# A change to a kernel

A Trainium2 kernel in Tile. Each change is traced through the code before it is run; then its result is given, and at the end why.

## The inputs

From the reference program:

~~~python
D_MODEL = 1024
BATCH = 1
SEQ = 512
DEPTH = 1
DEC_BATCH = 1
DEC_SEQ = 64
PAST_LEN = 512
CHUNK = 64
EPS = 1e-6
NEG_INF = -1e30
A_HEADS = 4
A_DK = 128
A_DV = 128
A_QK = A_HEADS * A_DK
A_WIDTH = A_HEADS * A_DV
A_CONV = 4
B_HEADS = 4
B_DQK = 64
B_DV = 2 * B_DQK
B_QK = B_HEADS * 2 * B_DQK
B_WIDTH = B_HEADS * B_DV
Q_BLOCK = 128
C_WINDOWS = (2, 4, 8, 16)
C_GROUPS = 4
C_GROUP_DIM = 128
C_WIDTH = C_GROUPS * C_GROUP_DIM
C_POOL_BUF = 15
MIX_WIDTH = A_WIDTH + B_WIDTH + C_WIDTH
IN_WIDTHS = (A_QK, A_QK, A_WIDTH, A_WIDTH, A_HEADS, A_HEADS, B_QK, B_QK, B_WIDTH, C_WIDTH)
IN_WIDTH = 2 * A_QK + 2 * A_WIDTH + 2 * A_HEADS + 2 * B_QK + B_WIDTH + C_WIDTH
D_FF = 2816
FFN_CONV = 3
kernel_name = 'hybrid_stream_deltanet_diffattn_pool_step'
_drawn_inputs = setup_inputs
def setup_inputs(seed: int = 0) -> dict:
    key = jax.random.key(seed)
    ks = jax.random.split(key, 32)
    f32 = jnp.float32
    def nrm(k, shape, s):
        return jax.random.normal(k, shape, f32) * s
    a_log = jnp.log(jax.random.uniform(ks[12], (DEPTH, A_HEADS), f32, 1.0, 16.0))
    dt = jax.random.uniform(ks[13], (DEPTH, A_HEADS), f32, 0.001, 0.1)
    return {
        'x_prompt': nrm(ks[0], (BATCH, SEQ, D_MODEL), 1.0),
        'x_sample': nrm(ks[1], (DEC_BATCH, DEC_SEQ, D_MODEL), 1.0),
        'state_delta': nrm(ks[2], (DEPTH, DEC_BATCH, A_HEADS, A_DK, A_DV), 0.5),
        'cache_qkv_conv': nrm(ks[3], (DEPTH, DEC_BATCH, A_CONV - 1, 3 * A_WIDTH), 1.0),
        'cache_k': nrm(ks[4], (DEPTH, DEC_BATCH, PAST_LEN, B_HEADS, 2 * B_DQK), 1.0),
        'cache_v': nrm(ks[5], (DEPTH, DEC_BATCH, PAST_LEN, B_HEADS, B_DV), 1.0),
        'cache_pool': nrm(ks[6], (DEPTH, DEC_BATCH, C_POOL_BUF, C_WIDTH), 1.0),
        'cache_ffn_conv': nrm(ks[7], (DEPTH, DEC_BATCH, FFN_CONV - 1, 2 * D_FF), 1.0),
        'norm_mix': 1.0 + nrm(ks[8], (DEPTH, D_MODEL), 0.05),
        'w_in': nrm(ks[9], (DEPTH, D_MODEL, IN_WIDTH), D_MODEL ** -0.5),
        'a_conv_w': nrm(ks[10], (DEPTH, A_CONV, 3 * A_WIDTH), A_CONV ** -0.5),
        'a_conv_b': nrm(ks[11], (DEPTH, 3 * A_WIDTH), 0.02),
        'a_log': a_log,
        'a_dt_bias': jnp.log(jnp.expm1(dt)),
        'a_norm': 1.0 + nrm(ks[14], (DEPTH, A_DV), 0.05),
        'b_lambda': nrm(ks[15], (DEPTH, 4, B_DQK), 0.1),
        'b_norm': 1.0 + nrm(ks[16], (DEPTH, B_DV), 0.05),
        'c_w': nrm(ks[17], (DEPTH, C_GROUPS, C_GROUP_DIM, C_GROUP_DIM), C_GROUP_DIM ** -0.5),
        'c_scale': 1.0 + nrm(ks[18], (DEPTH, C_WIDTH), 0.1),
        'w_out': nrm(ks[19], (DEPTH, MIX_WIDTH, D_MODEL), MIX_WIDTH ** -0.5),
        'norm_ffn': 1.0 + nrm(ks[20], (DEPTH, D_MODEL), 0.05),
        'ffn_up': nrm(ks[21], (DEPTH, D_MODEL, 2 * D_FF), D_MODEL ** -0.5),
        'ffn_conv_w': nrm(ks[22], (DEPTH, FFN_CONV, 2 * D_FF), FFN_CONV ** -0.5),
        'ffn_conv_b': nrm(ks[23], (DEPTH, 2 * D_FF), 0.02),
        'ffn_down': nrm(ks[24], (DEPTH, D_FF, D_MODEL), D_FF ** -0.5),
        'norm_final': 1.0 + nrm(ks[25], (D_MODEL,), 0.05),
    }
def setup_inputs(seed=0):
    import zlib
    import numpy as np
    out = dict(_drawn_inputs(seed))
    spreads = {}
    factors = {'a_norm': 3.858, 'b_norm': 2.747, 'ffn_conv_b': 4.554, 'cache_pool': 2.718}
    for name, (base, spread) in spreads.items():
        noise = np.random.default_rng([zlib.crc32(name.encode()), seed]).standard_normal(out[name].shape)
        drawn = base * np.exp(spread * noise) if base else spread * noise
        out[name] = jnp.asarray(drawn.astype(out[name].dtype))
    for name, factor in factors.items():
        out[name] = (out[name] * factor).astype(out[name].dtype)
    return out
~~~

## The kernel

This version passes the check below. Parts that the changes do not touch are left out, as marked.

~~~python
from contextlib import ExitStack, contextmanager
import numpy as np
import concourse.bass as bass
import concourse.tile as tile
from concourse import mybir
from concourse._compat import with_exitstack
F32 = mybir.dt.float32
F32R = mybir.dt.float32r
AF = mybir.ActivationFunctionType
ALU = mybir.AluOpType
AX = mybir.AxisListType
P = 128
D = 1024
KT = D // P
NP = 512
NS = 64
T = NP + NS
GAP = 3
SO = NP + GAP
TP = SO + P
CUT = 256
WARM = 12
PARTS = (slice(0, CUT), slice(CUT, T))
O0 = 512 - CUT
O1 = O0 + T
EPS = 1e-6
HEADS = 4
DFF = 2816
FT = DFF // P
NEG = -1e30
LAM_INIT = 0.8 - 0.6
WINDOWS = (2, 4, 8, 16)
PARAMS = (
# ... lines 34 to 38 left out
    ident = np.eye(P, dtype=np.float32)
# ... lines 40 to 50 left out
def hybrid_step(ctx: ExitStack, tc: tile.TileContext, I, O):
    nc = tc.nc
    PSUM = bass.MemoryType.PSUM
    const = ctx.enter_context(tc.tile_pool(name="const", bufs=1))
    wp = ctx.enter_context(tc.tile_pool(name="weights", bufs=2))
    act = ctx.enter_context(tc.tile_pool(name="act", bufs=1))
    dram = ctx.enter_context(tc.tile_pool(name="scratch", bufs=1, space=bass.MemoryType.DRAM))
    psg = ctx.enter_context(tc.tile_pool(name="psg", bufs=2, space=PSUM))
    psm = ctx.enter_context(tc.tile_pool(name="psm", bufs=4, space=PSUM))
# ... lines 60 to 62 left out
    def ordered(ins, ns):
        tc.keep_in_program_order(ins)
        clock[0] += ns
    def mm(out, lhsT, rhs, start=True, stop=True):
        n = 1
        for d in rhs.shape[1:]:
            n *= d
        ordered(nc.tensor.matmul(out, lhsT=lhsT, rhs=rhs, start=start, stop=stop),
                n / 2.4 if rhs.dtype == F32R else max(54, n / 0.6))
    def transpose(out, in_, identity):
        ordered(nc.tensor.transpose(out=out, in_=in_, identity=identity), 107)
    def spawn(gen, delay=0):
        active.append([clock[0] + delay, gen])
    def advance():
        while True:
            due = [c for c in active if c[0] <= clock[0]]
            if not due:
                return
            c = min(due, key=lambda c: c[0])
            try:
                wait = next(c[1])
                c[0] = clock[0] + wait
            except StopIteration:
                active.remove(c)
    def skip():
        clock[0] = max(clock[0], min(c[0] for c in active))
        advance()
    def drive(stream):
        for blocked in stream:
            if blocked:
                skip()
            else:
                advance()
    def after(flag):
        while flag not in done:
            yield True
    def until(test):
        while not test():
            yield 300
    def bank(name="m"):
        return psm.tile([P, 512], F32, name="m")
    NSLOT = 8
    def act_tile():
        return act.tile([P, T], F32R, name="a", bufs=NSLOT)
# ... lines 107 to 127 left out
    left = [len(list(weight_sources())) - 2]
# ... lines 129 to 131 left out
    def fetch_weight():
        raw = wp.tile([P, 8, P], F32, name="w_raw")
        src = next(sources)
        kt = src.shape[1]
        nc.sync.dma_start(raw[:, :kt], src)
        return raw[:, :kt]
    def split_weight(raw):
        kt = raw.shape[1]
        hi = wp.tile([P, 8, P], F32R, name="w_hi")
        lo = wp.tile([P, 8, P], F32R, name="w_lo")
        nc.scalar.copy(hi[:, :kt], raw)
        last_split[0] = nc.vector.tensor_sub(lo[:, :kt], raw, hi[:, :kt].bitcast(F32)).ins
        return [(hi[:, k], lo[:, k]) for k in range(kt)]
    def load_weight():
        if left[0]:
            left[0] -= 1
            loaded.append(split_weight(pending.pop() if pending else fetch_weight()))
            if left[0] > 4:
                pending.append(fetch_weight())
    def weights():
        if not loaded:
            load_weight()
        ws = loaded.pop(0)
        load_weight()
        return ws
    def gemm(xs):
        ps = psg.tile([P, 1024], F32, name="g")
# ... lines 159 to 170 left out
    def accumulate(ps, ws, xs, start, stop):
        for k, ((wh, wl), (xh, xl)) in enumerate(zip(ws, xs)):
            for i, (w, x) in enumerate(((wh, xh), (wh, xl), (wl, xh))):
                for r in PARTS:
                    mm(ps[:, O0:O1][:, r], w, x[:, r], start=start and k + i == 0,
                       stop=stop and k == len(ws) - 1 and i == 2)
                yield False
    def gemm_part(ps, ws, xs, k, r):
        (wh, wl), (xh, xl) = ws[k], xs[k]
        for i, (w, x) in enumerate(((wh, xh), (wh, xl), (wl, xh))):
            mm(ps[:, O0:O1][:, r], w, x[:, r], start=k + i == 0, stop=k == KT - 1 and i == 2)
    def over_tokens(out, r5, pool, stacked=None):
        dg = []
        for c in range(5):
            n = P if c < 4 else NS
            dg.append(pool.tile([P, P], F32, name="dg", bufs=5))
# ... lines 187 to 199 left out
    cst = const.tile([P, 4 * P + 64 + 8 + 64], F32, name="cst")
    ones = const.tile([P, P], F32, name="ones")
    par = const.tile([P, 512], F32, name="par")
    epst = const.tile([P, 20], F32, name="mhalf")
    nc.vector.memset(ones, 1.0)
    nc.vector.memset(epst, -0.5)
    ident, tri, strict, mneg = (cst[:, j * P:(j + 1) * P] for j in range(4))
# ... lines 207 to 214 left out
    def col(nm, i):
        return par[:, off[nm] + i:off[nm] + i + 1]
    def rsqrt(out, x, bias=0.0):
        if bias:
            nc.gpsimd.tensor_scalar_add(out, x, bias)
            x = out
        nc.gpsimd.tensor_tensor(out, x, epst[:x.shape[0], :x.shape[1]], op=ALU.pow)
    x1_d = dram.tile([P, KT, T], F32, name="x1_d")
    x2_d = dram.tile([P, KT, T], F32, name="x2_d")
    def wide_pair():
        return [act.tile([P, KT, T], F32R, name="wide", bufs=2) for _ in range(2)]
# ... lines 226 to 228 left out
    ab = abstack.enter_context(tc.tile_pool(name="ab", bufs=1, side="right", reuse_waits="tile"))
    wab = ab.tile([P, KT, P], F32R, name="wab")
    nc.gpsimd.memset(wab.bitcast(F32), 0.0)
    vec = ab.tile([P, 264], F32, name="vec")
    wab_raw = ab.tile([P, KT, 8], F32, name="wab_raw")
    startstack = ExitStack()
    sp = startstack.enter_context(tc.tile_pool(name="start", bufs=1, side="right", reuse_waits="tile"))
    xs = [sp.tile([P, 2, T], F32, name=f"x{j}") for j in range(KT // 2)]
    raws = []
    def load_first(queue, parts):
        for w in range(2):
            if len(raws) <= w:
                raws.append((wp.tile([P, 8, P], F32, name="w_raw"), next(sources)))
            raw, src = raws[w]
            queue.dma_start(raw[:, parts], src[:, parts])
# ... lines 244 to 255 left out
    pg = psg.tile([P, 1024], F32, name="g")
    def keep_warm(n):
        for _ in range(n):
            mm(pg[:, 512:640], ones, ones)
    keep_warm(WARM)
    rstd1 = const.tile([P, T], F32, name="rstd1")
    r5 = const.tile([P, 5], F32, name="r5")
    nc.vector.memset(r5, 1.0)
    qscale = const.tile([P, 5], F32, name="qscale")
    qneg = const.tile([P, 5], F32, name="qneg")
    last_lo = [None]
    def token_sums(sq, r5):
        pss = bank()
        for c in range(5):
            n = P if c < 4 else NS
            mm(pss[:n, c:c + 1], sq[:, c * P:c * P + n], ones[:, 0:1])
        nc.vector.tensor_scalar(r5[:, :4], pss[:, :4], 1.0 / D, EPS, op0=ALU.mult, op1=ALU.add)
        nc.vector.tensor_scalar(r5[:NS, 4:5], pss[:NS, 4:5], 1.0 / D, EPS, op0=ALU.mult, op1=ALU.add)
        rsqrt(r5, r5)
    def first_products():
        his = [wp.tile([P, 8, P], F32R, name="w_hi") for _ in range(2)]
        los = [wp.tile([P, 8, P], F32R, name="w_lo") for _ in range(2)]
        def split_first(w, r):
            tc.keep_in_program_order(nc.scalar.copy(his[w][:, r], raws[w][0][:, r]))
            nc.vector.tensor_sub(los[w][:, r], raws[w][0][:, r], his[w][:, r].bitcast(F32))
        def scaled_rows(k):
            x = xs[k // 2][:, k % 2]
            hi, lo = hmix[k]
            tc.keep_in_program_order(nc.scalar.activation(hi, x, AF.Identity, scale=col("norm_mix", k)))
            last_lo[0] = nc.vector.scalar_tensor_tensor(lo, x, col("norm_mix", k), hi.bitcast(F32),
                                                        op0=ALU.mult, op1=ALU.subtract).ins
        def products(w, k):
            hi, lo = hmix[k]
            for i, (a, b) in enumerate(((his, hi), (los, hi), (his, lo))):
                for r in PARTS:
                    mm(ps[w][:, O0:O1][:, r], a[w][:, k], b[:, r], start=k + i == 0, stop=k == KT - 1 and i == 2)
        ps = [psg.tile([P, 1024], F32, name="g") for _ in range(2)]
        total = sp.tile([P, T], F32, name="total")
        def add_squares(j):
            sq = sp.tile([P, 2, T], F32, name="sq", bufs=2)
            tc.keep_in_program_order(nc.scalar.activation(sq.rearrange("p k t -> p (k t)"),
                                                          xs[j].rearrange("p k t -> p (k t)"), AF.Square))
            if j == 0:
                nc.vector.tensor_add(total, sq[:, 0], sq[:, 1])
            else:
                for k in range(2):
                    nc.vector.tensor_add(total, total, sq[:, k])
# ... lines 303 to 330 left out
        spawn(scales(total, decay_rows(ab_ps)), 600)
    def scales(total, abT):
        token_sums(total, r5)
        yield 300
        chain = decays(abT)
        wait = next(chain)
        spawn(chain, wait)
        scale = over_tokens(rstd1, r5, sp, qscale[:, 4:5])
        next(scale)
# ... lines 340 to 348 left out
    def finish_start():
        yield from until(lambda: "decays" in done)
        startstack.close()
        abstack.close()
        done.add("start")
    oq = off["a_conv_w"]
    ah = const.tile([P, 60], F32, name="ah")
    ahw = ah[:, :48].rearrange("p (j t) -> p j t", j=4)
    fw = par[:, off["ffn_conv_w"]:][:, :132].rearrange("p (j t) -> p j t", j=3)
    fcor = const.tile([P, 2 * FT, 2], F32, name="fcor")
    def conv_history():
        cache = par[:, off["cache_ffn_conv"]:][:, :88].rearrange("p (j t) -> p j t", j=2)
        tmp = const.tile([P, 2 * FT], F32, name="fcor_t")
        nc.vector.tensor_mul(fcor[:, :, 0], cache[:, 0], fw[:, 0])
        nc.vector.tensor_mul(tmp, cache[:, 1], fw[:, 1])
        nc.vector.tensor_add(fcor[:, :, 0], fcor[:, :, 0], tmp)
        nc.vector.tensor_mul(fcor[:, :, 1], cache[:, 1], fw[:, 0])
    an_h = const.tile([P, 1], F32, name="an_h")
    bn_s = const.tile([P, 1], F32, name="bn_s")
    mixed = {}
    early, early_ps = [], []
    gt = const.tile([P, 5, HEADS], F32, name="gt")
    eb1 = const.tile([P, 5, HEADS], F32, name="eb1")
    dec = const.tile([P, 3, 5, HEADS], F32, name="dec")
    lam = const.tile([P, 4], F32, name="lam")
    coef = const.tile([P, 1], F32, name="coef")
    ngam = const.tile([P, 5, HEADS], F32, name="ngam")
    gsum = const.tile([P, 5, HEADS], F32, name="gsum")
    gsum_d = dram.tile([20, P], F32, name="gsum_d")
    gam, tail, last = dec[:, 0], dec[:, 1], dec[:, 2]
    nlam = lam[:, 3:4]
# ... lines 380 to 382 left out
    def decay_products():
        nc.vector.tensor_copy(wab[:, :, 0:8], wab_raw)
        nc.vector.tensor_sub(wab[:, :, 32:40], wab_raw, wab[:, :, 0:8].bitcast(F32))
        return [bank() for _ in PARTS]
    def decay_products_of(ps, ks):
        for k in ks:
            for i in range(2):
                for q, r in zip(ps, PARTS):
                    mm(q[:, :r.stop - r.start], wab[:, k], hmix[k][i][:, r],
                       start=k + i == 0, stop=k == KT - 1 and i == 1)
    def decay_rows(ps):
        abT = ab.tile([40, TP], F32, name="abT")
        nc.vector.memset(abT[:, T:], 0.0)
        for q, r in zip(ps, PARTS):
            nc.scalar.copy(abT[:, r], q[:40, :r.stop - r.start])
        return abT
    def lambdas():
        lprod = ab.tile([P, 2, 64], F32, name="lprod")
# ... lines 401 to 413 left out
    def decays(abT):
# ... lines 415 to 417 left out
        abt = ab.tile([P, 5, 8], F32, name="abt")
        nc.vector.tensor_mul(abt, pt[:, :40].rearrange("p (c e) -> p c e", c=5),
                             r5.unsqueeze(2).broadcast_to([P, 5, 8]))
        y = ab.tile([P, 5, HEADS], F32, name="y")
# ... lines 422 to 425 left out
        t1 = ab.tile([P, 5, HEADS], F32, name="t1")
        t2 = ab.tile([P, 5, HEADS], F32, name="t2")
        z = ab.tile([P, 5, HEADS], F32, name="z")
        z2 = ab.tile([P, 5, HEADS], F32, name="z2")
# ... lines 430 to 441 left out
        ea = ab.tile([P, HEADS], F32, name="ea")
# ... lines 443 to 456 left out
        grow = ab.tile([20, P], F32, name="grow")
# ... lines 458 to 461 left out
    cout = const.tile([P, 2, 3, 12], F32, name="cout")
    with ExitStack() as ctx2:
        dp = ctx2.enter_context(tc.tile_pool(name="proj", bufs=1, reuse_waits="tile"))
        L = 15 + NP + 15 + NS
        def kq_tile():
            return dp.tile([P, 2, TP], F32, name="kq", bufs=6)
        def v_tile():
            return dp.tile([P, TP], F32, name="vT", bufs=3)
        def wide_tmp():
            return dp.tile([P, L], F32, name="tmp", bufs=3)
        kq, vT = {}, {}
        blk_d = dram.tile([80, 1024], F32, name="blk")
        inv_d = dram.tile([80, 1024], F32, name="inv")
        hist = par[:, off["cache_qkv_conv"]:][:, :36].rearrange("p (j t) -> p j t", j=3)
        def conv_rows(t, dst, ps, scaled=True):
# ... lines 477 to 490 left out
            def finish():
                for to, _, by in parts:
                    nc.vector.tensor_mul(to, to, by)
                return conv_taps(t, dst, u)
            unscaled.append(finish)
        def conv_taps(t, dst, u):
            n = SO + NS
            c = dst[:, :n]
            nc.scalar.activation(c, u[:, GAP:], AF.Identity, scale=ahw[:, 3, t:t + 1], bias=ah[:, 48 + t:49 + t])
            for j in (2, 1, 0):
                tap = nc.vector.scalar_tensor_tensor(c, u[:, j:j + n], ahw[:, j, t:t + 1], c, op0=ALU.mult, op1=ALU.add)
            nc.gpsimd.tensor_copy(cout[:, 0, :, t], u[:, NP:NP + 3])
            nc.gpsimd.tensor_copy(cout[:, 1, :, t], u[:, n:n + 3])
            e = u[:, :n]
            nc.scalar.activation(e, c, AF.Tanh)
            nc.vector.scalar_tensor_tensor(c, e, 1.0, c, op0=ALU.add, op1=ALU.mult)
            return tap.ins
# ... lines 508 to 510 left out
        def front(h):
            kT, qT = kq[h][:, 0], kq[h][:, 1]
            st = dq.tile([P, 2, 5], F32, name="st", bufs=4)
            kt = dq.tile([P, 5, P], F32, name="kt", bufs=4)
            vs = dq.tile([P, 5, P], F32, name="vs", bufs=4)
            p5 = bank()
            def tokens(src, ps, i):
                parts = []
                for c in range(5):
                    x = ps[:, c * P:(c + 1) * P] if c < 4 else p5[:, i * P:(i + 1) * P]
                    transpose(x, src[:, starts[c]:starts[c] + P], ident)
                    parts.append(x)
                return parts
            sums = dq.tile([P, 5, P], F32, name="XT", bufs=4)
# ... lines 525 to 533 left out
            root = dq.tile([P, 5], F32, name="root", bufs=2)
            rsqrt(root, st[:, 0])
            nc.vector.tensor_mul(root, root, st[:, 0])
            w = dq.tile([P, 5], F32, name="w", bufs=2)
            nc.vector.tensor_mul(w, st[:, 0], eb1[:, :, h])
            nc.vector.reciprocal(w, w)
            wt = dq.tile([P, 5], F32, name="wt", bufs=2)
# ... lines 541 to 546 left out
            U = dq.tile([P, 5, 2, P], F32, name="U", bufs=4)
            nc.gpsimd.memset(U[:, 4, :, NS:], 0.0)
            for c in range(5):
# ... lines 550 to 554 left out
                Dm = dq.tile([P, P], F32, name="tq", bufs=2)[:, :n]
# ... lines 556 to 590 left out
        def gates():
            yield from until(lambda: "inverted" in done)
            for h in range(HEADS):
                yield from until(lambda: h in zs)
                e = wide_tmp()[:, :T]
                nc.scalar.activation(e, zs[h], AF.Tanh, scale=0.5)
                with tc.issue_after(last_inv[0]):
                    nc.vector.scalar_tensor_tensor(zs[h], e, 1.0, zs[h], op0=ALU.add, op1=ALU.mult)
                yield 1380
            done.add("gates")
        def levels(pair, inv):
            def neg(out, x):
                nc.scalar.activation(out, x, AF.Copy, scale=-1.0)
            lo, hi = slice(0, 32), slice(32, 64)
            lo2, hi2 = slice(64, 96), slice(96, 128)
            for j, f in enumerate(pair):
                Xc = f["Xc"] = dq.tile([P, 5, 32], F32, name="Xc", bufs=2)
                XTc = dq.tile([P, 5, 32], F32, name="XTc")
                XT = f["T"] = dq.tile([P, 5, P], F32, name="XT", bufs=4)
                X64 = f["X64"] = dq.tile([P, 4, 64], F32, name="X64", bufs=2)
# ... lines 611 to 620 left out
            for f in pair:
# ... lines 622 to 627 left out
                Y = f["Y"] = dq.tile([P, 5, 32], F32, name="Y", bufs=2)
# ... lines 629 to 631 left out
            for f in pair:
                XT, Y = f["T"], f["Y"]
# ... lines 634 to 650 left out
            for f in pair:
                XT = f["T"]
# ... lines 653 to 656 left out
        def scan(c):
            n = P if c < 4 else NS
            heads = [fs[h] for h in range(HEADS)]
            for f in heads:
                if c == 4:
                    f["o"] = f["K"]
                    f["sso"] = dq.tile([P, 5], F32, name="sso", bufs=4)
                    nc.vector.memset(f["sso"], 0.0)
                    S = dq.tile([P, P], F32, name="S", bufs=8)
# ... lines 666 to 671 left out
            for f in heads:
# ... lines 673 to 675 left out
                else:
                    mm(f["pa"][:n, 0:P], kq[f["h"]][:, 0, starts[c]:starts[c] + n], f["S"])
                    f["R"] = dq.tile([P, P], F32, name="R", bufs=4)
# ... lines 679 to 681 left out
            for f in heads:
                mm(f["pa"][:n, P:2 * P], f["T"][:n, c, :n], f["R"][:n])
                f["e"] = dq.tile([P, P], F32, name="e", bufs=4)
# ... lines 685 to 690 left out
            for f in heads:
                mm(f["pa"][:, 2 * P:3 * P], f["kt"][:n, c], f["e"][:n])
                Sn = dq.tile([P, P], F32, name="S", bufs=8)
# ... lines 694 to 696 left out
                    nc.vector.scalar_tensor_tensor(Sn, f["S"], last[:, c, f["h"]:f["h"] + 1],
                                                   f["pa"][:, 2 * P:3 * P], op0=ALU.mult, op1=ALU.add)
# ... lines 699 to 701 left out
            for f in heads:
# ... lines 703 to 705 left out
                else:
                    tq = dq.tile([P, P], F32, name="tq", bufs=2)
                    nc.scalar.activation(tq[:n], f["pa"][:n, 0:P], AF.Copy, scale=gam[:n, c, f["h"]:f["h"] + 1])
                    nc.vector.tensor_add(oraw[:n, c], tq[:n], f["pa"][:n, 3 * P:4 * P])
                tq = dq.tile([P, P], F32, name="tq", bufs=2)
# ... lines 711 to 717 left out
        def delta_out(f):
# ... lines 719 to 721 left out
            sc = dq.tile([P, 5], F32, name="osc", bufs=2)
# ... lines 723 to 753 left out
        pout = const.tile([P, 2, 15, 4], F32, name="pout")
        pooled = []
        def pool_rows(g):
            ps = yield from gemm(hmix)
            xp = dp.tile([P, L], F32, name="xp", bufs=4)
            nc.gpsimd.memset(xp[:, :15], 0.0)
            nc.gpsimd.tensor_copy(xp[:, 15 + NP:30 + NP],
                                  par[:, off["cache_pool"]:][:, :60].rearrange("p (i g) -> p i g", g=4)[:, :, g])
            nc.vector.tensor_mul(xp[:, 15:15 + NP], ps[:, O0:O0 + NP], rstd1[:, :NP])
            nc.vector.tensor_mul(xp[:, 30 + NP:], ps[:, O0 + NP:O1], rstd1[:, NP:])
            nc.gpsimd.tensor_copy(pout[:, 0, :, g], xp[:, NP:NP + 15])
            nc.gpsimd.tensor_copy(pout[:, 1, :, g], xp[:, L - 15:])
            pooled.append(xp)
        def windows():
            yield from until(lambda: "gates" in done)
            for g in range(4):
                yield from until(lambda: g < len(pooled))
                xp = pooled[g]
                win = WINDOWS[g]
# ... lines 773 to 780 left out
                fix = dp.tile([P, 16], F32, name="fix", bufs=2)
                f = slice(15, 14 + win)
                nc.vector.tensor_mul(fix[:, :win - 1], src[:, f], invc[:, g, :win - 1])
                nc.vector.tensor_sub(xp[:, f], fix[:, :win - 1], xp[:, f])
                for r in (slice(14 + win, 15 + NP), slice(30 + NP, L)):
                    nc.vector.scalar_tensor_tensor(xp[:, r], src[:, r], 1.0 / win, xp[:, r],
                                                   op0=ALU.mult, op1=ALU.subtract)
                yield 1000
            nc.sync.dma_start(O["pool"], pout)
            cw = pools["cw"] = wide_tmp()[:, :512].rearrange("p (g d) -> p g d", g=4)
            nc.sync.dma_start(cw, I["c_w"])
            done.add("windows")
        aq = {}
        def attn_proj(h):
# ... lines 795 to 799 left out
            for i in range(3):
                if i == 2:
                    if h == 3:
                        yield from after("values0")
                    dst.append(v_tile())
                ps = yield from gemm(hmix)
                if i == 0:
                    nc.vector.tensor_mul(dst[i][:, :T], ps[:, O0:O1], rstd1)
                else:
                    nc.scalar.copy(dst[i][:, :T], ps[:, O0:O1])
            aq[h] = dst
        astack = ExitStack()
        def attention():
            ap = astack.enter_context(tc.tile_pool(name="attn", bufs=2, reuse_waits="tile"))
            pools["attn"] = ap
            flight = [0]
            def value_rows(srcT, h):
                pp, p5 = bank(), bank()
                for c in range(5):
                    n = P if c < 4 else NS
                    transpose(pp[:, c * P:(c + 1) * P] if c < 4 else p5[:NS, :P], srcT[:, c * P:c * P + n], ident)
                sb = ap.tile([P, 5, P], F32, name="v_out", bufs=3)
                nc.vector.tensor_mul(sb[:, :4], pp.rearrange("p (c d) -> p c d", c=4),
                                     r5[:, :4].unsqueeze(2).broadcast_to([P, 4, P]))
                nc.vector.tensor_scalar_mul(sb[:NS, 4], p5[:NS, :P], r5[:NS, 4:5])
                nc.sync.dma_start(O["p_v"][h], sb[:, :4])
                nc.sync.dma_start(O["s_v"][h], sb[:NS, 4])
                return sb
            def cached(h):
                ckT = ap.tile([P, NP], F32, name="ckT")
                nc.sync.dma_start(ckT, I["cache_k"][h])
                cv = ap.tile([P, 4, P], F32, name="cv", bufs=3)
                nc.sync.dma_start(cv, I["cache_v"][h])
                return ckT, cv
            def scores_sample(a):
                qT, kT, ckT = a["qT"], a["kT"], a["ckT"]
                pm, pn = bank(), bank()
                for m in range(2):
                    r = slice(64 * m, 64 * m + 64)
                    mm(pm[r], qT[r, NP:T], ckT[r])
                    mm(pn[r, :NS], qT[r, NP:T], kT[r, NP:T])
                mx = ap.tile([P, 4], F32, name="mx")
                nc.vector.reduce_max(mx[:, 0:1], pm, axis=AX.X)
                nc.vector.reduce_max(mx[:, 1:2], pn[:, :NS], axis=AX.X)
                nc.vector.tensor_max(mx[:, 0:1], mx[:, 0:1], mx[:, 1:2])
                nc.vector.tensor_mul(mx[:, 0:1], mx[:, 0:1], qneg[:, 4:5])
                pr = ap.tile([P, T], F32, name="pr")
                nc.scalar.activation(pr[:, :NP], pm, AF.Exp, scale=qscale[:, 4:5], bias=mx[:, 0:1], accum_out=mx[:, 2:3])
                nc.scalar.activation(pr[:, NP:], pn[:, :NS], AF.Exp, scale=qscale[:, 4:5], bias=mx[:, 0:1],
                                     accum_out=mx[:, 3:4])
                nc.vector.tensor_add(mx[:, 2:3], mx[:, 2:3], mx[:, 3:4])
                nc.vector.reciprocal(mx[:, 2:3], mx[:, 2:3])
                nc.vector.tensor_mul(mx[:, 2:3], mx[:, 2:3], coef)
                ew = ap.tile([P, 64], F32, name="ew")
                nc.vector.tensor_scalar_mul(ew, stack2, mx[:, 2:3])
                return pr, ew
            def values_sample(a, pr, ew):
                pw = bank()
                for c in range(5):
                    n = P if c < 4 else NS
                    mm(pw[:n, c * 64:(c + 1) * 64], pr[:, c * P:c * P + n], ew)
                wt = ap.tile([P, 5, 64], F32, name="wts")
                nc.scalar.copy(wt[:, :4], pw[:, :256].rearrange("p (c q) -> p c q", c=4))
                nc.scalar.copy(wt[:NS, 4], pw[:NS, 256:320])
                yield 2400
                po = pw
                for c in range(5):
                    n = P if c < 4 else NS
                    mm(po[:NS, :P], wt[:n, c], a["cv"][:, c] if c < 4 else a["v"][:NS, 4], start=c == 0, stop=c == 4)
                nc.vector.tensor_copy(a["o"][:NS, 4], po[:NS, :P])
                junk = ap.tile([P, P], F32, name="junk")
                nc.scalar.activation(junk[:NS], a["o"][:NS, 4], AF.Square, accum_out=a["ss"][:NS, 4:5])
                a["left"] -= 1
                flight[0] -= 1
            def scores(a, j):
                nk = (j + 1) * P
                st = ap.tile([P, 4], F32, name="stat", bufs=4)
                pr = []
                maps = [bank()[:, :nk], bank()[:, :nk]]
                for m in range(2):
                    r = slice(64 * m, 64 * m + 64)
                    mm(maps[m], a["qT"][r, j * P:(j + 1) * P], a["kT"][r, :nk])
                for m in range(2):
                    nc.vector.memset(maps[m][:64, nk - 64:], NEG)
                    nc.vector.reduce_max(st[:, m:m + 1], maps[m], axis=AX.X)
                nc.vector.tensor_scalar_mul(st[:, :2], st[:, :2], qneg[:, j:j + 1])
                for m in range(2):
                    p_m = ap.tile([P, NP], F32, name=f"p{m}", bufs=3)
                    nc.scalar.activation(p_m[:, :nk], maps[m], AF.Exp, scale=qscale[:, j:j + 1], bias=st[:, m:m + 1],
                                         accum_out=st[:, 2 + m:3 + m])
                    pr.append(p_m)
                nc.vector.tensor_copy(a["l1"][:, j:j + 1], st[:, 2:3])
                nc.vector.reciprocal(st[:, 3:4], st[:, 3:4])
                nc.vector.scalar_tensor_tensor(st[:, 3:4], st[:, 3:4], nlam, st[:, 2:3], op0=ALU.mult, op1=ALU.mult)
                nc.vector.scalar_tensor_tensor(pr[0][:, :nk], pr[1][:, :nk], st[:, 3:4], pr[0][:, :nk],
                                               op0=ALU.mult, op1=ALU.add)
                return pr[0]
            def values(a, j, pr):
                nk = (j + 1) * P
                pw = bank()
                for c in range(j + 1):
                    transpose(pw[:, c * P:(c + 1) * P], pr[:, c * P:(c + 1) * P], ident)
                wt = ap.tile([P, NP], F32, name="wt")
                nc.scalar.copy(wt[:, :nk], pw[:, :nk])
                yield 400 + nk
                po = pw
                for c in range(j + 1):
                    mm(po[:, :P], wt[:, c * P:(c + 1) * P], a["v"][:, c], start=c == 0, stop=c == j)
                nc.vector.tensor_copy(a["o"][:, j], po[:, :P])
                junk = ap.tile([P, P], F32, name="junk")
                nc.scalar.activation(junk, a["o"][:, j], AF.Square, accum_out=a["ss"][:, j:j + 1])
                a["left"] -= 1
                flight[0] -= 1
            def attn_out(a):
                yield from until(lambda: a["left"] == 0 and "pooled" in done)
                h, oatt, l1s, sso = a["h"], a["o"], a["l1"], a["ss"]
                nc.vector.tensor_mul(l1s, l1s, l1s)
                nc.vector.tensor_scalar_mul(l1s, l1s, EPS)
                nc.vector.scalar_tensor_tensor(sso, sso, 1.0 / P, l1s, op0=ALU.mult, op1=ALU.add)
                sc = ap.tile([P, 5], F32, name="osc")
                rsqrt(sc, sso)
                for c in range(5):
                    n = P if c < 4 else NS
                    nc.vector.tensor_scalar_mul(oatt[:n, c], oatt[:n, c], sc[:n, c:c + 1])
                yield 3500
                pp, p5 = bank(), bank()
                for c in range(5):
                    n = P if c < 4 else NS
                    transpose(pp[:, c * P:(c + 1) * P] if c < 4 else p5[:, :n], oatt[:n, c], ident[:n, :n])
                hi, lo = mixed[4 + h]
                for ps, x, y in ((pp, 0, NP), (p5[:, :NS], NP, T)):
                    nc.scalar.activation(hi[:, x:y], ps, AF.Identity, scale=bn_s)
                    nc.vector.scalar_tensor_tensor(lo[:, x:y], ps, bn_s, hi[:, x:y].bitcast(F32),
                                                   op0=ALU.mult, op1=ALU.subtract)
                done.add(f"out{h}")
            nxt = cached(0)
            yield 3000
            for h in range(HEADS):
                yield from until(lambda: h in aq)
                ckT, cv = nxt
                kT, qT, vf = aq[h]
                nc.sync.dma_start(O["k"][h], kT[:, :T])
                if h < HEADS - 1:
                    nxt = cached(h + 1)
                v = value_rows(vf, h)
                done.add(f"values{h}")
                yield 920
                a = dict(h=h, qT=qT, kT=kT, v=v, cv=cv, ckT=ckT, left=5)
                a["o"] = ap.tile([P, 5, P], F32, name="oatt", bufs=4)
                a["l1"] = ap.tile([P, 5], F32, name="l1s", bufs=4)
                a["ss"] = ap.tile([P, 5], F32, name="sso", bufs=4)
                nc.vector.memset(a["ss"], 0.0)
                nc.vector.memset(a["l1"], 1.0)
                flight[0] += 1
                spawn(values_sample(a, *scores_sample(a)), 6600)
                yield 1500
                for j in (3, 2, 1, 0):
                    yield from until(lambda: flight[0] < 3)
                    flight[0] += 1
                    spawn(values(a, j, scores(a, j)), 2800 + (j + 1) * 450)
                    yield 2700 + (j + 1) * 300
                spawn(attn_out(a), 0)
        zs, fs, pools = {}, {}, {}
        def own_weight(src):
            raw = wp.tile([P, 8, P], F32, name="w_raw")[:, :4]
            nc.sync.dma_start(raw, src)
            hi, lo = (act_tile()[:, :512].rearrange("p (k m) -> p k m", m=P) for _ in range(2))
            nc.scalar.copy(hi, raw)
            nc.vector.tensor_sub(lo, raw, hi.bitcast(F32))
            return [(hi[:, k], lo[:, k]) for k in range(4)]
        def projections():
            nonlocal dq
            for h in range(HEADS):
                kq[h], vT[h] = kq_tile(), v_tile()
                first = first_products() if h == 0 else None
                for i, t in enumerate((4 + h, h, 8 + h)):
                    early_rows = h == 0 and i < 2
                    ps = next(first) if early_rows else (yield from gemm(hmix))
                    if not early_rows:
                        yield from after("scaled")
                    conv_rows(t, vT[h] if i == 2 else kq[h][:, i], ps, not early_rows)
                    if h == 0 and i == 1:
                        next(first, None)
                        spawn(finish_start(), 3000)
                    if h == 1 and i == 0:
                        yield from after("start")
                        dq = dstack.enter_context(tc.tile_pool(name="delta", bufs=1, reuse_waits="tile"))
                        spawn(front(0), 3500)
                if h:
                    spawn(front(h), 6500)
            spawn(gates(), 0)
            spawn(windows(), 0)
            for h in range(HEADS):
                ps = yield from gemm(hmix)
# ... lines 994 to 1010 left out
            for m in range(KT):
                if m == 0:
                    ws, ps = weights(), psg.tile([P, 1024], F32, name="g")
                    for g in range(4):
                        hi, lo = mixed[8 + g]
                        pc = psg.tile([P, 1024], F32, name="g")
                        for r, x in ((slice(0, CUT), 15), (slice(CUT, NP), 15), (slice(NP, T), 30)):
                            mm(pc[:, O0:O1][:, r], pools["cw"][:, g], pooled[g][:, x + r.start:x + r.stop])
                        nc.scalar.activation(hi, pc[:, O0:O1], AF.Identity, scale=col("c_scale", g))
                        nc.vector.scalar_tensor_tensor(lo, pc[:, O0:O1], col("c_scale", g), hi.bitcast(F32),
                                                       op0=ALU.mult, op1=ALU.subtract)
                        yield False
                        r = slice(2 * g, 2 * g + 2)
                        yield from accumulate(ps, ws[r], [mixed[i] for i in order[r]], g == 0, g == 3)
                    done.add("pooled")
                else:
                    ps = yield from gemm([mixed[i] for i in order])
                xr = pools["attn"].tile([P, T], F32, name="xr")
# ... lines 1029 to 1031 left out
                if m in (4, 5):
                    early.append(own_weight(w_out[m - 4, :, 8:]))
            yield from after("out2")
            for m in range(2):
                early_ps.append(psg.tile([P, 1024], F32, name="g"))
# ... lines 1037 to 1041 left out
    with tc.tile_pool(name="ffn", bufs=1, reuse_waits="tile") as fp:
        h2, hid = [], []
        rstd = fp.tile([P, T], F32, name="rstd")
        fout = fp.tile([P, 2, 2, 2 * FT], F32, name="fout")
        fstack = ExitStack()
        def wide_slot(i):
            return fp.tile([P, T], F32R, name=f"w{i}")
        def token_scale(squares):
            yield 2500
            sq = squares[0]
            for x in squares[1:]:
                nc.vector.tensor_add(sq, sq, x)
            yield 2550
            r5 = fp.tile([P, 5], F32, name="r5")
            nc.vector.memset(r5, 1.0)
            token_sums(sq, r5)
            yield from over_tokens(rstd, r5, fp)
            done.add("rstd")
        def token_rows(m, xr, chunks):
            pp, p5 = bank(), bank() if 4 in chunks else None
            where = {c: (pp[:, c * P:(c + 1) * P], P) if c < 4 else (p5[:NS, :P], NS) for c in chunks}
            for c, (src, n) in where.items():
                transpose(src, xr[:, c * P:c * P + n], ident)
            for c, (src, n) in where.items():
                junk = op["fin"].tile([P, P], F32, name="junk", bufs=2)
                nc.scalar.activation(junk[:n], src, AF.Square, scale=D ** -0.5, accum_out=op["part"][:n, c, m:m + 1])
                nc.vector.tensor_mul(op["yt"][c][m // 4][:n, (m % 4) * P:(m % 4 + 1) * P], src,
                                     op["nf"][:n, m * P:(m + 1) * P])
            return
            yield
        def end_rows(xr):
            nf, part = op["nf"][:, (KT - 1) * P:], op["part"]
            src = [bank()[:, :P] for _ in range(2)]
            for c in range(2):
                transpose(src[c], xr[:, c * P:(c + 1) * P], ident)
            for c in range(2):
                junk = op["fin"].tile([P, P], F32, name="junk", bufs=2)
                nc.scalar.activation(junk, src[c], AF.Square, scale=D ** -0.5, accum_out=part[:, c, KT - 1:])
                nc.vector.tensor_mul(op["yt"][1 - c][1][:, 384:], src[1 - c], nf)
            for c in range(2):
                y0, y1 = op["yt"][c]
                ssf = op["fin"].tile([P, 2], F32, name="ssf", bufs=2)
                nc.vector.tensor_add(ssf[:, 0:1], part[:, c, KT - 1:], op["sums"][:, c:c + 1])
# ... lines 1085 to 1095 left out
        def last_rows(xr, chunks):
            yield from token_rows(KT - 1, xr, chunks)
            part = op["part"]
            for c in chunks:
                n = P if c < 4 else NS
                yt = op["yt"][c]
                ssf = op["fin"].tile([P, 2], F32, name="ssf", bufs=2)
                nc.vector.tensor_add(ssf[:n, 0:1], part[:n, c, KT - 1:], op["sums"][:n, c:c + 1])
# ... lines 1104 to 1109 left out
        def last_weights():
            tags = [("t", 16)] * 6 + [("u", 2)] * 2 + [("c", 3)] * 2 + [("s", 2)] * 2
            ws = []
            for a in range(0, FT, 8):
                kt = min(8, FT - a)
                raw = wp.tile([P, 8, P], F32, name="w_raw")
                nc.sync.dma_start(raw[:, :kt], I["ffn_down"][KT - 1, :, a:a + kt])
                for b in range(0, kt, 4):
                    n = min(4, kt - b)
                    hi, lo = (fp.tile([P, T], F32R, name=nm, bufs=bufs)[:, :n * P].rearrange("p (k m) -> p k m", m=P)
# ... lines 1120 to 1125 left out
        def feed_forward():
            squares = []
            for m in range(KT):
# ... lines 1129 to 1137 left out
                hi = fp.tile([P, T], F32R, name="t", bufs=16)
                lo = fp.tile([P, T], F32R, name="t", bufs=16)
# ... lines 1140 to 1146 left out
            def conv(t, ps):
                u = fp.tile([P, T], F32, name="u", bufs=2)
                nc.vector.tensor_mul(u, ps[:, O0:O1], rstd)
                c = fp.tile([P, T], F32, name="c", bufs=3)
# ... lines 1151 to 1161 left out
            for f in range(FT):
# ... lines 1163 to 1172 left out
                s = fp.tile([P, T], F32, name="s", bufs=2)
# ... lines 1174 to 1186 left out
            fin = op["fin"] = fstack.enter_context(tc.tile_pool(name="fin", bufs=1, reuse_waits="tile"))
            op["nf"] = fin.tile([P, D], F32, name="nf")
            nc.sync.dma_start(op["nf"], I["norm_final"].partition_broadcast(P))
            op["yt"] = [[fp.tile([P, T], F32R, name="t", bufs=16).bitcast(F32)[:, :512] for _ in range(2)]
                        for c in range(5)]
            op["part"] = fin.tile([P, 5, KT], F32, name="part")
            op["sums"] = fin.tile([P, 5], F32, name="sums")
            nc.vector.memset(op["part"], 0.0)
            for m in range(KT - 1):
# ... lines 1196 to 1198 left out
                xr = fin.tile([P, T], F32, name="xr", bufs=2)
# ... lines 1200 to 1204 left out
            xr = fin.tile([P, T], F32, name="xr", bufs=2)
# ... lines 1206 to 1214 left out
                        nc.vector.tensor_scalar_add(op["sums"], op["sums"], EPS)
# ... lines 1216 to 1227 left out
_OUTS = (
# ... lines 1229 to 1232 left out
OUT_K = (0, 1, 2, 3, 8, 9, 10, 11, 4, 5, 6, 7)
def _feeds(inputs):
    def get(nm, *shape):
        return np.asarray(inputs[nm]).reshape(shape)
    def tiles(w):
        k, m = w.shape
        return w.reshape(k // P, P, m // P, P).transpose(2, 1, 0, 3)
# ... lines 1240 to 1259 left out
def _returned(o):
    def rows(a):
        return a.transpose(1, 2, 3, 0).reshape(a.shape[1], a.shape[2], -1)
    conv, pool, ffn = (rows(o[nm]) for nm in ("conv", "pool", "ffn"))
    k = o["k"].transpose(2, 0, 1)
    v = o["p_v"].transpose(2, 1, 0, 3).reshape(NP, HEADS, P)
    out = (o["y_prompt"][None], o["y_sample"][None], o["p_delta"], o["s_delta"], conv[0], conv[1], k[:NP], k[NP:],
           v, o["s_v"].transpose(1, 0, 2), pool[0], pool[1], ffn[0], ffn[1])
    return tuple(np.ascontiguousarray(a if i < 2 else a[None, None]) for i, a in enumerate(out))
def kernel(**inputs):
# ... lines 1270 to 1275 left out
    for nm, a in feeds.items():
        arrays[f"in_{nm}_dram"] = a
        ins[nm] = nc.dram_tensor(f"in_{nm}_dram", a.shape, mybir.dt.from_np(a.dtype), kind="ExternalInput").ap()
    for nm, shape in _OUTS:
        outs[nm] = nc.dram_tensor(f"out_{nm}_dram", shape, F32, kind="ExternalOutput").ap()
# ... lines 1281 to 1285 left out
~~~

## The check

Each version is built for the chip and then run in the instruction-level simulator with its race detector on. The run must end, and the outputs must be finite and agree with the reference within bounds. A version can fail by a data race, a semaphore race, a deadlock, NaN or inf, wrong values, a read of memory that it has not written, or a refusal by the build. The simulator fills memory that was never written with NaN and refuses most reads of bytes that still belong to an earlier tile. Tile gives a tile its slot at its first write; tiles of one tag take their slots in the order in which the code first writes them, while other ready work may be reordered; a deadlock over slots is found when the kernel is built.

## Change 1, to the kernel above

~~~diff
--- before.py
+++ after.py
@@ -875,22 +875,30 @@
                 nk = (j + 1) * P
                 st = ap.tile([P, 4], F32, name="stat", bufs=4)
                 pr = []
-                maps = [bank()[:, :nk], bank()[:, :nk]]
+                r = [slice(0, 64), slice(64, 128)]
+                if j > 1:
+                    maps = [bank()[:, :nk] for _ in range(2)]
+                else:
+                    both = bank()[:, :2 * nk].rearrange("p (m k) -> p m k", m=2)
+                    maps = [both[:, m] for m in range(2)]
                 for m in range(2):
-                    r = slice(64 * m, 64 * m + 64)
-                    mm(maps[m], a["qT"][r, j * P:(j + 1) * P], a["kT"][r, :nk])
-                for m in range(2):
-                    nc.vector.memset(maps[m][:64, nk - 64:], NEG)
-                    nc.vector.reduce_max(st[:, m:m + 1], maps[m], axis=AX.X)
+                    mm(maps[m], a["qT"][r[m], j * P:(j + 1) * P], a["kT"][r[m], :nk])
+                if j > 1:
+                    for m in range(2):
+                        nc.vector.memset(maps[m][:64, nk - 64:], NEG)
+                        nc.vector.reduce_max(st[:, m:m + 1], maps[m], axis=AX.X)
+                else:
+                    nc.vector.memset(both[:64, :, nk - 64:], NEG)
+                    nc.vector.reduce_max(st[:, :2], both, axis=AX.X)
                 nc.vector.tensor_scalar_mul(st[:, :2], st[:, :2], qneg[:, j:j + 1])
-                for m in range(2):
+                l1 = a["l1"][:, j:j + 1]
+                for m, total in ((1, st[:, 3:4]), (0, l1)):
                     p_m = ap.tile([P, NP], F32, name=f"p{m}", bufs=3)
                     nc.scalar.activation(p_m[:, :nk], maps[m], AF.Exp, scale=qscale[:, j:j + 1], bias=st[:, m:m + 1],
-                                         accum_out=st[:, 2 + m:3 + m])
-                    pr.append(p_m)
-                nc.vector.tensor_copy(a["l1"][:, j:j + 1], st[:, 2:3])
+                                         accum_out=total)
+                    pr.insert(0, p_m)
                 nc.vector.reciprocal(st[:, 3:4], st[:, 3:4])
-                nc.vector.scalar_tensor_tensor(st[:, 3:4], st[:, 3:4], nlam, st[:, 2:3], op0=ALU.mult, op1=ALU.mult)
+                nc.vector.scalar_tensor_tensor(st[:, 3:4], st[:, 3:4], nlam, l1, op0=ALU.mult, op1=ALU.mult)
                 nc.vector.scalar_tensor_tensor(pr[0][:, :nk], pr[1][:, :nk], st[:, 3:4], pr[0][:, :nk],
                                                op0=ALU.mult, op1=ALU.add)
                 return pr[0]
@@ -921,16 +929,20 @@
                 for c in range(5):
                     n = P if c < 4 else NS
                     nc.vector.tensor_scalar_mul(oatt[:n, c], oatt[:n, c], sc[:n, c:c + 1])
-                yield 3500
-                pp, p5 = bank(), bank()
-                for c in range(5):
-                    n = P if c < 4 else NS
-                    transpose(pp[:, c * P:(c + 1) * P] if c < 4 else p5[:, :n], oatt[:n, c], ident[:n, :n])
+                yield 3500 if h == HEADS - 1 else 4800
                 hi, lo = mixed[4 + h]
-                for ps, x, y in ((pp, 0, NP), (p5[:, :NS], NP, T)):
+                for chunks in (range(4), (4,)):
+                    pp = bank()
+                    for c in chunks:
+                        n = P if c < 4 else NS
+                        transpose(pp[:, c % 4 * P:c % 4 * P + n], oatt[:n, c], ident[:n, :n])
+                    x, y = (0, NP) if len(chunks) == 4 else (NP, T)
+                    ps = pp[:, :y - x]
                     nc.scalar.activation(hi[:, x:y], ps, AF.Identity, scale=bn_s)
                     nc.vector.scalar_tensor_tensor(lo[:, x:y], ps, bn_s, hi[:, x:y].bitcast(F32),
                                                    op0=ALU.mult, op1=ALU.subtract)
+                    if len(chunks) == 4 and h < HEADS - 1:
+                        yield 2400
                 done.add(f"out{h}")
             nxt = cached(0)
             yield 3000
~~~

### Trace

1. Hunks in order.
- Hunk 1a (`scores`): for `j > 1` two `bank()` tiles of tag "m" (pool `psm`, bufs=4) as before. For `j <= 1` one bank, `both`, shaped [P, 2, nk], holds both maps.
- Hunk 1b: both matmuls are written first. For `j <= 1` one memset and one 3-D `reduce_max` into `st[:, :2]`.
- Hunk 1c: the Exp order becomes m=1, then m=0. Sums go to `st[:, 3:4]` and to `a["l1"][:, j:j+1]`. The `tensor_copy` is removed and `l1` replaces `st[:, 2:3]`.
- Hunk 2 (`attn_out`): the delay changes. The banks are taken one per chunk group, with a `yield 2400` between the groups for h < 3.

2. Size of `both`. The loop runs `j in (3, 2, 1, 0)`.
- j=3: nk=512, two banks. j=2: nk=384, two banks.
- j=1: nk=256, `bank()[:, :512]`; map 0 is columns 0-255, map 1 is columns 256-511, which is bytes 0-1023 and 1024-2047.
- j=0: nk=128; map 0 is columns 0-127, map 1 is columns 128-255.
- All of it lies within one 2 KiB bank, and nothing is out of bounds.

3. Does the second `start=True` spoil map 0? `mm` defaults to `start=True, stop=True`. The Trainium skill, "PSUM — Partial Sum Buffer", states that a first matmul clears the written-bits of the whole bank on its quadrants, but not the data. Each map is a single matmul and nothing accumulates afterwards, so map 0's values stay readable. The flags do no harm.

4. Which part of the array does each matmul use?
- m=0: `a["qT"][0:64, ...]` and `a["kT"][0:64, :nk]`, K=64, starting at partition 0.
- m=1: the same tiles at `[64:128]`, starting at partition 64.
- lhsT has 128 columns (`j * P:(j + 1) * P`), so both outputs cover PSUM partitions 0-127, all four quadrants.
- The Trainium skill, "TensorE: Matmul & The Clock Gate", states that the row position follows the start partition of lhsT and rhs, and that matmuls in distinct row groups run concurrently, starting a few ns apart.
- These are therefore two row tiles, (0,0) and (64,0), of one tiling mode.

5. Do two row tiles now write one bank × quadrant at once?
- Before the change, `maps = [bank()[:, :nk], bank()[:, :nk]]` gave each row tile its own live tile and so its own bank.
- For j=1 and j=0 both now write `both`: the same bank and the same quadrants, differing only in columns.
- The PSUM page states that different row tiles may not access one bank at the same time, that software must synchronise them, that disjoint columns of one bank × quadrant still collide, and that this case raised the collision error from four fp32 columns per matmul upward. Here each matmul has 256 or 128 columns.

6. Is there an ordering between the two matmuls?
- The loop `for m in range(2): mm(maps[m], ...)` writes them back to back.
- `ordered` calls `tc.keep_in_program_order(ins)`, which fixes issue order only.
- The column ranges are disjoint, so there is no write-after-write dependency on the bytes.
- Tile gives two TensorE instructions on one tile queue order only, and leaves the row-tile case to the author.
- In-order start and end still lets the second begin while the first is writing.
- The memset and `reduce_max` come after both matmuls, so no other engine's wait falls between them.
- The conflict stands, first at h=0, j=1, and again at j=0 and for every head.

7. Does the passing `scores_sample` do the same thing?
- There `mm(pm[r], qT[r, NP:T], ckT[r])` sends row tile 0 to partitions 0-63 and row tile 64 to partitions 64-127.
- These are different quadrants of one bank, which is not the case of step 5, where all four quadrants are shared. It gives the new code no cover.

8. The mask and the maximum for `j <= 1`.
- `both[:64, :, nk - 64:]` at j=1 is columns 192-255 and 448-511 on partitions 0-63. At j=0 it is columns 64-127 and 192-255. These match the earlier per-map masks.
- It is an fp32 VectorE write to PSUM, and the later steps (256 or 128 elements) stay inside the partition's row.
- `reduce_max(st[:, :2], both, axis=AX.X)` reduces the innermost axis of [P, 2, nk] to two values per partition. It has one PSUM input, and every byte read was written by a matmul.
- VectorE against TensorE and ScalarE on this bank is serialised by Tile's bank tracking.

9. The sums.
- The first trip, m=1, puts its sum in `st[:, 3:4]` and leaves `pr=[p1]`. The second, m=0, puts its sum in `l1` and leaves `pr=[p0, p1]`. The indices match the later use.
- `st[:, 2:3]` is no longer written, and its two readers are gone: the copy is removed and the product now reads `l1`.
- Would `accum_out` add onto the 1.0 from `memset(a["l1"], 1.0)`? The `st` tile is never cleared, yet the old code took `accum_out=st[:, 2 + m:3 + m]` and produced finite, correct sums. Adding onto unwritten NaN would have failed, so the output overwrites.
- Column 4 of `l1` keeps its 1.0.
- `attn_out` squares `l1s` only after `a["left"] == 0`, which is traced after all `scores` calls of the head, so Tile's dependencies cover it.
- Tags `p0` and `p1` keep bufs=3 and one tile per call.

10. `attn_out` indices.
- `c % 4 * P` gives 0, 128, 256, 384 for the first group with n=128, then `ps = pp[:, :512]` into `hi[:, 0:512]`.
- For c=4 the transpose writes `pp[:, 0:64]` from `oatt[:64, 4]`, then `ps = pp[:, :64]` into `hi[:, 512:576]`.
- Both read only written columns. `len(range(4))` is 4 and `len((4,))` is 1.
- The c=4 transpose uses 64 rows but has a bank of its own, so no row-tile sharing arises here.

11. Slots of tag "m".
- Each `pp` is allocated, written and read with no yield in between. The `yield 2400` comes after its last reader, so no bank is held across it.
- `scores` takes one bank fewer for `j <= 1`, so pressure on the four slots falls.
- `done.add(f"out{h}")` comes later for h < 3. `after("out2")` still waits for it, and h=0 and h=1 are spawned earlier.
- The readers of `mixed[4 + h]` are in left-out lines, and the verdict does not rest on them.

12. Weighing. Sizes, masks, sums and slots close in steps 2, 3 and 8 to 11. The fault of steps 4 to 6 is present on every schedule: for `j <= 1`, two matmuls from row tiles 0 and 64 write the same bank and quadrants with only queue order between them. The forecast is a PSUM bank conflict reported as a data race at h=0, j=1. A refusal of the same pair at build time is the lesser possibility.

Verdict before the run: it fails with a data race (chance of passing: 17 in 100).

### Result

The version failed with a data race.

~~~text
PsumBankConflict: PSUM bank conflict (core 0): PE WRITE(m_3607) and the earlier PE WRITE(m_3607) both use PSUM bank 6, partitions 0-31, and nothing orders them: the earlier instruction is PE instruction #1960 and engine PE is only synchronized with PE instructions through #1949. PSUM collision: two Tensor Engine matmuls from different row tiles (stationary operands at SBUF partitions 0 and 64, tiling mode 64x128) write the same PSUM bank quadrant (partitions 0-127 and 0-127) without ordering. The PE array runs different row tiles of one tiling mode concurrently; on trn2 this is NRT error 1004 (PSUM_COLLISION) at 4 or more fp32 columns per matmul and silently wrong sums at 1-2 columns.
Prior Instruction I-3608 :  PE Matmult wait:S[DVE_49]>=484 out=[dt.float32@m_3607_set:[[512, 128], [1, 256]]] in=[dt.float32@kq_2071_set:[[1286, 64], [1, 256]], dt.float32@kq_2071_set+771:[[1286, 64], [1, 128]]] start_tensor_calc=True stop_tensor_calc=True tile_size=(64, 128) tile_position=(0, 0) 
Current Instruction I-3609 :  PE Matmult out=[dt.float32@m_3607_set+256:[[512, 128], [1, 256]]] in=[dt.float32@kq_2071_set+82304:[[1286, 64], [1, 256]], dt.float32@kq_2071_set+83075:[[1286, 64], [1, 128]]] start_tensor_calc=True stop_tensor_calc=True tile_size=(64, 128) tile_position=(64, 0)  update:S[PE_49]+=8
~~~

## Trying a fix

Steps 4 to 6 found it: I-3608 and I-3609 are the m=0 and m=1 matmuls into `both` (m_3607, bank 6, offsets 0 and 256). The repair can make the second wait for the first; a mask between them does so and keeps the shared bank.

~~~diff
--- before.py
+++ after.py
@@ -884,4 +884,6 @@
                 for m in range(2):
                     mm(maps[m], a["qT"][r[m], j * P:(j + 1) * P], a["kT"][r[m], :nk])
+                    if j <= 1:
+                        nc.vector.memset(maps[m][:64, nk - 64:], NEG)
                 if j > 1:
                     for m in range(2):
@@ -889,5 +891,4 @@
                         nc.vector.reduce_max(st[:, m:m + 1], maps[m], axis=AX.X)
                 else:
-                    nc.vector.memset(both[:64, :, nk - 64:], NEG)
                     nc.vector.reduce_max(st[:, :2], both, axis=AX.X)
                 nc.vector.tensor_scalar_mul(st[:, :2], st[:, :2], qneg[:, j:j + 1])
~~~

The map 0 mask waits for the first matmul. Tile serialises different engines within one bank of a tile, so the second matmul waits for that mask and hence for the first. Its start flag clears bits, not the masked data. No tile is added. The risk is that the bank dependency is not drawn for disjoint columns, or that an unrelated fault was hidden; both seem less likely than a pass. Chance of passing: 86 in 100.

The patched version passed the check.

The run confirms the repair: for `j <= 1` the second matmul now waits for the mask on map 0, which itself waits for the first. This cures the fault in the simulator; it was not run on a chip. The shared bank and single `reduce_max` stay; given up are the single memset for both maps and the overlap of the two row tiles. Hunk 2 passed together with the rest.

## Why change 1 failed

The deciding rule, in the message and in the Trainium skill, "PSUM — Partial Sum Buffer", alike: different row tiles of one tiling mode run concurrently and may not write one bank × quadrant unsynchronised, disjoint columns included. Before the change `maps = [bank()[:, :nk], bank()[:, :nk]]` gave each row tile a live tile, and so a bank, of its own.

A chip would be harmed (not run): that page reports error 1004 from 4 fp32 columns per matmul, and these write 256 or 128.

The trace in hindsight. Steps 4 to 6 decided it and hold; the message bears out step 2's arithmetic for j=1. The result settles the doubt of step 12: the build accepted the pair and the race detector caught it. The head is likely h=0; the message does not name it. Step 8's bank serialisation between engines is what the repair rests on, and the patched version passed with it. Step 9 inferred from the passing code alone that `accum_out` overwrites; the patched version sums into `l1`, preset to 1.0, and agrees with the reference, in the simulator only. Step 11 placed the readers of `mixed[4 + h]` in left-out lines.

To carry over. When a change packs several matmul outputs into one PSUM tile, check the start partitions of each matmul's operands and the quadrants of its output: different row tiles of one tiling mode writing one bank × quadrant with only queue order between them can collide, even on disjoint columns; a bank each, or a wait or an explicit drain between them, cures it.
